# A change to a kernel

A Trainium2 kernel in Tile. Each change is traced through the code before it is run; then its result is given, and at the end why.

## The inputs

From the reference program:

~~~python
D_MODEL = 1024
BATCH = 1
SEQ = 512
DEPTH = 2
HEAD_DIM = 64
ROPE_THETA = 10000.0
NORM_EPS = 1e-6
QBLK = 128
A_HEADS = 8
A_KV_HEADS = 2
A_GROUP = A_HEADS // A_KV_HEADS
A_WIDTH = A_HEADS * HEAD_DIM
NSA_BRANCHES = 3
CMP_LEN = 32
CMP_STRIDE = 16
CMP_HIDDEN = 2 * HEAD_DIM
SEL_LEN = 64
SEL_TOPK = 16
A_WINDOW = 512
FORCED_SCORE = 1e4
B_HEADS = 8
B_KV_HEADS = 1
B_GROUP = B_HEADS // B_KV_HEADS
B_WIDTH = B_HEADS * HEAD_DIM
B_WINDOW = 128
C_WIDTH = 512
C_GROUP_CH = 16
C_GROUPS = C_WIDTH // C_GROUP_CH
C_STATE = 64
DT_MIN = 1e-3
DT_MAX = 1e-1
D_FF = 4 * D_MODEL
N_BRANCH = 3
IN_WIDTHS = (A_WIDTH, NSA_BRANCHES * 2 * A_KV_HEADS * HEAD_DIM, NSA_BRANCHES * A_HEADS, B_WIDTH, 2 * B_KV_HEADS * HEAD_DIM, C_WIDTH, N_BRANCH * D_MODEL)
IN_COLS = sum(IN_WIDTHS)
kernel_name = 'hybrid_nsa_swa_s5_block'
~~~

The reference program's inputs, by name, type and shape:

~~~text
x: float32 [1, 512, 1024]
positions: int32 [1, 512]
norm_mix: float32 [2, 1024]
w_in: float32 [2, 1024, 5528]
nsa_cmp_pos: float32 [2, 2, 32, 64]
nsa_cmp_w1: float32 [2, 2, 2048, 128]
nsa_cmp_w2: float32 [2, 2, 128, 64]
swa_sinks: float32 [2, 8]
s5_a_re: float32 [2, 32, 64]
s5_a_im: float32 [2, 32, 64]
s5_log_dt: float32 [2, 32]
s5_b_re: float32 [2, 32, 64, 16]
s5_b_im: float32 [2, 32, 64, 16]
s5_c_re: float32 [2, 32, 16, 64]
s5_c_im: float32 [2, 32, 16, 64]
s5_d: float32 [2, 512]
s5_glu_w: float32 [2, 512, 512]
s5_glu_b: float32 [2, 512]
w_branch_a: float32 [2, 512, 1024]
w_branch_b: float32 [2, 512, 1024]
w_branch_c: float32 [2, 512, 1024]
w_out: float32 [2, 1024, 1024]
norm_mlp: float32 [2, 1024]
w_mlp_up: float32 [2, 1024, 4096]
w_mlp_down: float32 [2, 4096, 1024]
norm_final: float32 [1024]
~~~

## The kernel

This version passes the check below. Parts that the changes do not touch are left out, as marked.

~~~python
import math
from contextlib import ExitStack, contextmanager
import numpy as np
import concourse.bass as bass
import concourse.tile as tile
from concourse import mybir
F32 = mybir.dt.float32
F32R = mybir.dt.float32r
AF = mybir.ActivationFunctionType
OP = mybir.AluOpType
AX = mybir.AxisListType
PSUM = bass.MemoryType.PSUM
DRAM = bass.MemoryType.DRAM
L, S, D = 2, 512, 1024
KT = D // 128
TT = S // 128
NEG = -1e38
STB = 0
# ... lines 19 to 24 stand in the diff
C_IF = 896
C_E = 928
C_SG = 944
C_NSG = 945
C_HPI = 946
C_N = 948
def constants():
    c = np.zeros((128, C_N), np.float32)
    p = np.arange(128)
    later = p[None, :] > p[:, None]
    c[:, C_MA + 384:C_MA + 512] = np.where(later, NEG, 0.0)
    c[:, C_MB:C_MB + 128] = np.where(later, 0.0, NEG)
    c[:, C_MB + 128:C_MB + 256] = np.where(later, NEG, 0.0)
    n = np.arange(32)
    for t in range(TT):
        ok = (16 * n[None, :] + 31 <= 128 * t + p[:, None]) & (n[None, :] < 31)
        c[:, C_MC + 32 * t:C_MC + 32 * t + 32] = np.where(ok, 0.0, NEG)
    c[:, C_IF:C_IF + 32] = (10000.0 ** (-np.arange(32) / 32.0)).astype(np.float32)[None, :]
    for h in range(16):
        c[112 + h, C_E + h] = 1.0
    c[:64, C_SG], c[64:, C_SG] = 1.0, -1.0
    c[:64, C_NSG], c[64:, C_NSG] = -1.0, 1.0
    c[:, C_HPI] = math.pi / 2
    return c
def bcast_rows(ap1d, n):
    return bass.AP(tensor=ap1d.tensor, offset=ap1d.offset, ap=[[0, 128], [1, n]])
class Trunk:
    def __init__(self, ctx, tc, I, out, layers=L, dbg=None):
        self.ctx, self.tc, self.nc, self.I, self.out, self.layers = ctx, tc, tc.nc, I, out, layers
        self.dbg = dbg or {}
        self.bg, self.turned = [], {}
        ent = ctx.enter_context
        self.cp = ent(tc.tile_pool(name="cp", bufs=1))
        self.wp = ent(tc.tile_pool(name="wp", bufs=3))
        self.hp = ent(tc.tile_pool(name="hp", bufs=1))
        self.dr = ent(tc.tile_pool(name="dr", bufs=1, space=DRAM))
    def dump(self, name, ap):
        if name in self.dbg:
            self.nc.sync.dma_start(self.dbg[name], ap)
    @contextmanager
    def after(self, pins):
        with ExitStack() as s:
            for i in pins:
                s.enter_context(self.tc.issue_after(i.ins))
            yield
    def spawn(self, gen, delay=1):
        item = [delay, gen]
        self.bg.append(item)
        return item
    def advance(self, item):
        try:
            item[0] = next(item[1]) or 1
        except StopIteration:
            self.bg.remove(item)
    def tick(self):
        for item in list(self.bg):
            item[0] -= 1
            if item[0] <= 0:
                self.advance(item)
    def drain(self, *items):
        for item in items or list(self.bg):
            while item in self.bg:
                self.advance(item)
    @contextmanager
    def banks(self, **bufs):
        with self.tc.tile_pool(name="ps", bufs=1, reuse_waits="tile", space=PSUM) as p:
            self.ps, self.nb = p, bufs
            yield
    def bank(self, tag):
        return self.ps.tile([128, 512], F32, name="b_" + tag, tag=tag, bufs=self.nb[tag])
    def raw(self, src, a, b):
        raw = self.wp.tile([128, a, b], F32, name="wr", tag="wr", bufs=2)
        self.nc.sync.dma_start(raw, src)
        return raw
    def piece(self, src, a, b, eng=None):
        if eng == "add" or eng == "fill" and self.early:
            return self.split_add(src, self.raw(src, a, b))
        return self.split(self.raw(src, a, b), None if eng == "fill" else eng)
    def split_add(self, src, raw):
        nc = self.nc
        hi = self.wp.tile(raw.shape, F32R, name="wh", tag="wh", bufs=3)
        lo = self.wp.tile(raw.shape, F32R, name="wl", tag="wl", bufs=3)
        nc.scalar.activation(lo, raw, AF.Copy, scale=-1.0)
        nc.scalar.copy(hi, raw)
        nc.gpsimd.dma_start(lo, src, accum_op=OP.add)
        return hi, lo
    def split(self, raw, eng=None):
        nc = self.nc
        hi = self.wp.tile(raw.shape, F32R, name="wh", tag="wh", bufs=3)
        lo = self.wp.tile(raw.shape, F32R, name="wl", tag="wl", bufs=3)
        nc.scalar.copy(hi, raw)
        (eng or nc.vector).tensor_tensor(lo, raw, hi.bitcast(F32), op=OP.subtract)
        return hi, lo
# ... lines 118 to 123 left out
    def setup(self):
# ... lines 125 to 135 left out
        nc.vector.memset(self.hpi, math.pi / 2)
    def reduce_angle(self, pool, ang, n, name):
        nc = self.nc
        k = pool.tile([128, n], F32, name=name + "_k")
        nc.vector.tensor_scalar(k, ang, 1.0 / (2 * math.pi), 12582912.0, op0=OP.mult, op1=OP.add)
        nc.vector.tensor_scalar(k, k, -12582912.0, None, op0=OP.add)
        c1 = 6.28125
        r2 = 2 * math.pi - c1
# ... lines 144 to 153 left out
    def rope_tables(self):
# ... lines 155 to 158 left out
        with self.tc.tile_pool(name="rt", bufs=1) as p:
            pi = p.tile([128, TT], mybir.dt.int32, name="posi")
            nc.sync.dma_start(pi, I["pos"])
            pf = p.tile([128, TT], F32, name="posf")
            nc.vector.tensor_copy(pf, pi)
# ... lines 164 to 205 left out
    def new_h(self):
        self.h = [self.hp.tile([128, KT, S], F32R, name=n, tag=n, bufs=1) for n in ("hh", "hl")]
# ... lines 208 to 231 left out
    def y_pool(self):
        self.yp_cm = self.tc.tile_pool(name="yp", bufs=1, side="right", reuse_waits="tile")
        self.yp = self.yp_cm.__enter__()
    def last_turn(self, tag):
        self.pins = [self.norm_turn(TT - 1, c, self.xlast[c], tag) for c in range(2)][1]
    def norm_turn(self, t, c, xg, tag):
# ... lines 238 to 243 left out
        return nc.scalar.copy(oh, b3), nc.vector.tensor_tensor(ol, b3, oh.bitcast(F32), op=OP.subtract)
    def first_norm(self, pa):
# ... lines 246 to 250 left out
        for t in range(TT):
# ... lines 252 to 255 left out
            elif t < 3:
                raw.append(self.raw(I["wkv01"][0, t - 1], 2, 512))
# ... lines 258 to 264 left out
        def gained(t):
            with self.after(self.pins):
# ... lines 267 to 269 left out
                xg.append([self.norm_half(t, c, r) for c in range(2)])
        def lead(t):
            if t < 2:
                with self.after([self.pow_done]):
                    pre.append(self.split(raw[t], nc.gpsimd))
# ... lines 275 to 277 left out
            if t == STB:
                with self.after(self.pins):
                    init.append(next(steps))
# ... lines 281 to 286 left out
        self.pins = [self.xg_done]
        gained(1)
        init, steps = [], self.s5_init(0, pa)
        with self.after([self.xg_done, self.sq_done]):
            next(steps)
        return lead, pre, init
    def s5_init(self, l, p):
        nc, I = self.nc, self.I
        V = nc.vector
        Q = nc.gpsimd
        self.r8 = self.cp.tile([128, 32], F32, name="r8", tag="r8", bufs=2)
        def t32(name):
            return p.tile([128, 32], F32, name=name)
        aa = p.tile([128, 2, 32], F32, name="s5a")
        Q.dma_start(aa, I["s5a"][l])
        dt = t32("dt")
        Q.dma_start(dt, bcast_rows(I["s5_log_dt"][l], 32))
        nc.scalar.activation(dt, dt, AF.Exp)
        ar, ai = aa[:, 0], aa[:, 1]
        mag, th, cs, sn = t32("mag"), t32("th"), t32("cs"), t32("sn")
        V.tensor_tensor(mag, dt, ar, op=OP.mult)
        nc.scalar.activation(mag, mag, AF.Exp)
        V.tensor_tensor(th, dt, ai, op=OP.mult)
        self.reduce_angle(p, th, 32, "s5")
        G3 = p.tile([128, 3, 6, 32], F32, name="G3", tag="gx", bufs=1)
        GA, GC, GS = (G3[:, i] for i in range(3))
        for k in range(6):
            V.tensor_scalar(GA[:, k], th, 8.0 * 2 ** k, None, op0=OP.mult)
        flat = [x.rearrange("p k g -> p (k g)") for x in (GA, GC, GS)]
        self.reduce_angle(p, flat[0], 192, "g8")
        yield
        self.sincos(p, th, 32, cs, sn, "s5")
        self.sincos(p, flat[0], 192, flat[1], flat[2], "g8")
        PR = p.tile([128, 9, 32], F32, name="PR")
        PI = p.tile([128, 9, 32], F32, name="PI")
        T1, T2 = (p.tile([128, 4, 32], F32, name=n) for n in ("T1", "T2"))
        def cmul(orr, oi, xr, xi, yr, yi, t1, t2, eng=V):
            eng.tensor_tensor(t1, xr, yr, op=OP.mult)
            eng.tensor_tensor(t2, xi, yi, op=OP.mult)
            eng.tensor_tensor(orr, t1, t2, op=OP.subtract)
            eng.tensor_tensor(t1, xr, yi, op=OP.mult)
            eng.tensor_tensor(t2, xi, yr, op=OP.mult)
            eng.tensor_tensor(oi, t1, t2, op=OP.add)
        V.memset(PR[:, 8], 1.0)
        V.memset(PI[:, 8], 0.0)
        V.tensor_tensor(PR[:, 7], mag, cs, op=OP.mult)
        V.tensor_tensor(PI[:, 7], mag, sn, op=OP.mult)
        cmul(PR[:, 6], PI[:, 6], PR[:, 7], PI[:, 7], PR[:, 7], PI[:, 7], T1[:, 0], T2[:, 0])
        b2 = [128, 2, 32]
        cmul(PR[:, 4:6], PI[:, 4:6], PR[:, 6:8], PI[:, 6:8], PR[:, 6:7].to_broadcast(b2), PI[:, 6:7].to_broadcast(b2),
             T1[:, 0:2], T2[:, 0:2])
        b4 = [128, 4, 32]
        cmul(PR[:, 0:4], PI[:, 0:4], PR[:, 4:8], PI[:, 4:8], PR[:, 4:5].to_broadcast(b4), PI[:, 4:5].to_broadcast(b4),
             T1, T2)
        V.tensor_tensor(mag, mag, mag, op=OP.mult)
        V.tensor_tensor(mag, mag, mag, op=OP.mult)
        V.tensor_tensor(self.r8, mag, mag, op=OP.mult)
        co_r, co_i, nr, dn, t1, t2 = (t32(n) for n in ("co_r", "co_i", "nr", "dn", "t1", "t2"))
        V.tensor_tensor(t1, ar, ar, op=OP.mult)
        V.tensor_tensor(t2, ai, ai, op=OP.mult)
        V.tensor_tensor(dn, t1, t2, op=OP.add)
        V.reciprocal(dn, dn)
        V.tensor_scalar(nr, PR[:, 7], -1.0, None, op0=OP.add)
        ni = PI[:, 7]
        V.tensor_tensor(t1, nr, ar, op=OP.mult)
        V.tensor_tensor(t2, ni, ai, op=OP.mult)
        V.tensor_tensor(t1, t1, t2, op=OP.add)
        V.tensor_tensor(co_r, t1, dn, op=OP.mult)
        V.tensor_tensor(t1, ni, ar, op=OP.mult)
        V.tensor_tensor(t2, nr, ai, op=OP.mult)
        V.tensor_tensor(t1, t1, t2, op=OP.subtract)
        V.tensor_tensor(co_i, t1, dn, op=OP.mult)
        yield PR, PI, co_r, co_i, GC, GS, T1, T2, cmul
    def s5_prep(self, l, init=None):
# ... lines 361 to 374 stand in the diff
                V.tensor_copy(s_[:, 1], GS[:, 3 * hl])
                for k in (1, 2):
                    n = 1 << k
                    bs = [128, n, 32]
# ... lines 379 to 385 stand in the diff
                ed = p.tile([128, 8, 16], F32, name="ed", bufs=nl)
                LQ.dma_start(ed, bcast_rows(I["s5_d"][l, q * 128:(q + 1) * 128], 128).rearrange("p (g h) -> p g h", g=8))
                loaded.append((bc, ed))
            LQ = nc.sync
            ZI = p.tile([128, 8, 144], F32, name="ZI")
            nc.scalar.copy(ZI[:, :, 0:128], self.ident[:, None, :].to_broadcast([128, 8, 128]))
            load(0)
            pins.close()
            yield PD[1]
            for q in range(4):
                pins.enter_context(self.after(self.pins))
                gs = slice(8 * q, 8 * q + 8)
                kd = self.dr.tile([16, 15, 8, 16], F32, name=f"kd{l}{q}")
                win_d = self.dr.tile([128, 8, 128], F32, name=f"win{l}{q}")
# ... lines 400 to 405 stand in the diff
                V.tensor_scalar(Y2, Y2, self.nsg, None, op0=OP.mult)
                V.tensor_scalar(ZI[:, :, 128:144], Z1, self.sg, None, op0=OP.mult)
                sh = [128, 8, 16]
                cr_b = co_r[:, gs, None].to_broadcast(sh)
                ci_b = co_i[:, gs, None].to_broadcast(sh)
                XX = p.tile([128, 576], F32, name="XX", tag="gx", bufs=1)[:, 0:512].rearrange("p (a b g h) -> p a b g h", a=2, b=2, g=8)
                X, TX = XX[:, 0], XX[:, 1]
                V.tensor_tensor(X[:, 0], Y1, cr_b, op=OP.mult)
                V.tensor_tensor(TX[:, 0], Y2, ci_b, op=OP.mult)
                V.tensor_tensor(X[:, 1], Y2, cr_b, op=OP.mult)
                V.tensor_tensor(TX[:, 1], Y1, ci_b, op=OP.mult)
                V.tensor_tensor(X[:, 0], X[:, 0], TX[:, 0], op=OP.add)
# ... lines 418 to 450 stand in the diff
                    bk = self.bank("t")
                    for i in range(n):
                        nc.tensor.matmul(bk[:, i * 144:(i + 1) * 144], wp_[:, g0 + i].rearrange("p s h -> p (s h)"), ZI[:, g0 + i], start=True, stop=True)
                    b3 = bk[:, 0:144 * n].rearrange("p (g c) -> p g c", g=n)
                    gn = slice(g0, g0 + n)
                    nc.scalar.copy(wi[:, gn], b3[:, :, 0:128])
                    V.tensor_tensor(ed[:, gn], ed[:, gn], b3[:, :, 128:144], op=OP.add)
# ... lines 458 to 465 stand in the diff
        part = lambda a, kt, ts: a[kt][:, ts] if isinstance(a, list) else a[:, kt, ts]
        banks = [self.bank("mm") for _ in range(TT)]
        ws = {}
        order = [(kp, t) for kp in range(4) for t in range(TT)]
        if lead:
            order[0:2 * TT] = [(kp, t) for a in (0, 2) for kp in range(2) for t in (a, a + 1)]
        for kp, t in order:
            if lead and kp == 0:
                lead(t)
            if kp < len(pre):
                ws[kp] = pre[kp]
            if kp not in ws:
                with self.after(self.turned[0] if lead and kp < 2 else []):
                    ws[kp] = self.piece(src[kp], 2, n, None if lead else eng)
            w = ws[kp]
            ts = slice(t, S, TT) if stride else slice(t * 128, (t + 1) * 128)
            for a, b in ((hh, 0), (hl, 0), (hh, 1)):
                for k in range(2):
                    kt = 2 * kp + k
                    nc.tensor.matmul(banks[t][:, 0:n], part(a, kt, ts), w[b][:, k], start=kt == 0 and b == 0 and a is hh, stop=kt == KT - 1 and b == 1)
            self.tick()
        for t in range(TT):
            evac(t, banks[t])
    def resident(self, pool, src, n=4):
        nc = self.nc
        hi, lo = [], []
        for kp in range(n):
            raw = self.wp.tile([128, 2, 512], F32, name="wr", tag="wr", bufs=2)
            nc.sync.dma_start(raw, src[kp])
            for k in range(2):
                h = pool.tile([128, 512], F32R, name="ah", tag="ah", bufs=self.nres)
                o = pool.tile([128, 512], F32R, name="al", tag="al", bufs=self.nres)
                nc.scalar.copy(h, raw[:, k])
                nc.vector.tensor_tensor(o, raw[:, k], h.bitcast(F32), op=OP.subtract)
                hi.append(h)
                lo.append(o)
        return hi, lo
    def add_x(self, t, c, bank):
        o = self.x[t][:, c * 512:(c + 1) * 512]
        self.nc.vector.tensor_tensor(o, bank, o, op=OP.add)
    def rope(self, pool, ps, t, out, shape):
        nc = self.nc
        n = int(np.prod(shape))
        a = pool.tile([128, *shape, 2, 32], F32, name="ropa", tag="ropa", bufs=1)
        b = pool.tile([128, *shape, 2, 32], F32, name="ropb", tag="ropb", bufs=1)
        for i in range(shape[0]) if len(shape) > 1 else [None]:
            pi, ai, bi = (ps, a, b) if i is None else (ps[:, i], a[:, i], b[:, i])
            p4 = pi.rearrange("p h (two i) -> p h two i", two=2)
            bs = [128, shape[-1], 2, 32]
            nc.vector.tensor_tensor(ai, p4, self.rcos[:, t, None].to_broadcast(bs), op=OP.mult)
            nc.vector.tensor_tensor(bi, p4[:, :, ::-1, :], self.rsin[:, t, None].to_broadcast(bs), op=OP.mult)
        names = " ".join("abc"[:len(shape)])
        a2, b2 = (x.rearrange(f"p {names} two i -> p ({names}) (two i)") for x in (a, b))
        nc.vector.tensor_tensor(out, a2, b2, op=OP.add)
    def mixing(self, l, h):
        tc = self.tc
# ... lines 522 to 531 stand in the diff
                    if l == 0:
                        pa = pool("pa")
                        *start, init = self.first_norm(pa.__enter__())
                    else:
                        start = [lambda t: t == TT - 1 and self.last_turn("y")]
                    self.project_init(l, pj)
                    if l == 0:
                        self.spawn(self.s5_prep(0, init), PD[0])
                    self.project_kv01(l, h, pj, *start)
                    self.project_kv2(l, h, pj)
                    self.project_qb(l, h, pj)
                    self.project_qa(l, h, pj)
# ... lines 544 to 555 stand in the diff
                self.scan_branch(l, h, p, fill, ya, ga, merged)
            with self.banks(mm=8):
                return self.w_out(l)
    def scan_branch(self, l, h, p, fill, ya, ga, merged):
        self.s5_u(l, h, p)
        z = [p.tile([128, 4, S], F32R, name=n, tag=n) for n in ("zh", "zl")]
        scan = self.spawn(self.s5(l, z, p), 2)
        for _ in fill:
            self.tick()
        for _ in self.merge(l, 0, ya, merged, ga):
            self.tick()
        gc, yc = [], None
        for ct in range(KT):
            if scan not in self.bg and yc is None:
                yc = self.glu(l, z, p)
            for _ in self.gate_tile(l, 2, ct, h, gc):
                self.tick()
        self.drain()
        yc = yc or self.glu(l, z, p)
        self.dump(f"yc{l}", yc[0].bitcast(F32))
        self.m = [], []
        for _ in self.merge(l, 2, yc, merged, gc):
            pass
    def q_pools(self, right, pool):
        merged = right.enter_context(pool("mp")).tile([128, KT, S], F32, name="merged")
        self.qp = right.enter_context(pool("qp"))
        return merged
    def s5_u(self, l, h, p):
        u = []
        def evac_u(s, b):
            if s == 0:
                u.append(p.tile([128, 2048], F32, name="u").rearrange("p (g s h) -> p g s h", g=32, s=4))
            self.nc.scalar.copy(u[0][:, :, s, :], b.rearrange("p (g h) -> p g h", g=32))
        self.proj_tok(h, self.I["wu"][l], 512, evac_u, stride=True, eng="add" if l == 0 else None)
        self.u = u[0]
    def s5(self, l, z, p):
        q = [self.s5_quarter(l, i, z, p) for i in range(4)]
        next(q[0])
        yield 2
        next(q[0])
        yield 3
        for i in range(1, 4):
            next(q[i])
            yield 2
            next(q[i - 1])
            yield 3
            next(q[i - 1], None)
            next(q[i])
            yield 3
        yield 3
        next(q[3])
        yield 3
        next(q[3], None)
    def s5_quarter(self, l, q, z, p):
        nc = self.nc
        V = nc.vector
        zh, zl = z
        kd, win_d, m_d, cs_d = self.s5d[q]
        win = p.tile([128, 8, 128], F32, name="win", bufs=1)
        tp = p.tile([128, 8, 8, 16], F32, name="tp", bufs=1)
        cst = p.tile([128, 2, 8, 64], F32, name="cst", bufs=1)
        nc.gpsimd.dma_start(win, win_d)
        nc.gpsimd.dma_start(cst, cs_d)
        win_k = bass.AP(tensor=kd.tensor, offset=kd.offset, ap=[[128, 8], [1920, 16], [1, 1024]])
        nc.gpsimd.dma_start(tp.rearrange("p s g h -> p (s g h)"), win_k)
        cosT, sinS = cst[:, 0], cst[:, 1]
        U = p.tile([128, 8, 64], F32, name="U", bufs=2)
        b = self.bank("t")
        for i in range(4):
            nc.tensor.transpose(b[:, i * 128:(i + 1) * 128], self.u[:, 8 * q + 2 * i:8 * q + 2 * i + 2], self.ident)
        b5 = b.rearrange("p (i c two) -> p i c two", i=4, two=2)
        for par in range(2):
            for hb in range(2):
                f = nc.scalar.copy
                f(U[64 * hb:64 * hb + 64, par::2, :], b5[64 * par:64 * par + 64, :, :, hb])
        yield
        mt = p.tile([128, 8, 128], F32, name="mt", bufs=1)
        nc.gpsimd.dma_start(mt, m_d)
# ... lines 634 to 643 left out
        V.tensor_tensor(A, b13, cosT, op=OP.mult)
        V.tensor_tensor(B, B, sinS, op=OP.mult)
        V.tensor_tensor(A, A, B, op=OP.add)
        for g in range(8):
            r = self.r8[:, 8 * q + g:8 * q + g + 1].to_broadcast([128, 64])
# ... lines 649 to 667 left out
        self.z_done = V.tensor_tensor(zl[:, q], t1, zh[:, q].bitcast(F32), op=OP.subtract)
    def glu(self, l, z, p):
        nc, I = self.nc, self.I
        V = nc.vector
# ... lines 672 to 677 left out
        for cp_ in range(2):
            w = self.piece(I["wglu"][l, cp_], 8, 128)
            for ci in range(2):
                ct = 2 * cp_ + ci
                banks.append(self.bank("mm"))
                for kt in range(4):
                    self.mm3(banks[ct], (w[0][:, 4 * ci + kt], w[1][:, 4 * ci + kt]), (zh[:, kt], zl[:, kt]), kt == 0, kt == 3)
        for ct in range(4):
# ... lines 686 to 694 left out
            V.scalar_tensor_tensor(ol, src, 0.5, oh.bitcast(F32), op0=OP.mult, op1=OP.subtract)
        return zh, zl
    def fill(self, l, h, yb, merged, ga):
        for ct in range(KT):
# ... lines 699 to 701 left out
        yield from self.merge(l, 1, yb, merged, eng="fill")
        for ct in range(KT):
            while self.q_free <= ct:
                yield 0
            yield from self.gate_tile(l, 0, ct, h, ga, "fill")
    def gate(self, l, br, ct, h, eng):
        w = self.piece(self.I["wg"][l, br, ct], 8, 128, eng)
        b = self.bank("mm")
        for kt in range(KT):
            self.mm3(b, (w[0][:, kt], w[1][:, kt]), (h[0][:, kt], h[1][:, kt]), kt == 0, kt == KT - 1)
# ... lines 712 to 714 left out
    def gate_first(self, l, br, ct, h, merged, eng=None):
        b = yield from self.gate(l, br, ct, h, eng)
        self.nc.scalar.activation(merged[:, ct], b, AF.Tanh, scale=0.5)
    def gate_tile(self, l, br, ct, h, out, eng=None):
        t = self.qp.tile([128, S], F32, name=f"gt{ct}", tag="q", bufs=8)
        b = yield from self.gate(l, br, ct, h, eng)
        self.nc.scalar.activation(t, b, AF.Tanh, scale=0.5)
        out.append(t)
    def merge(self, l, br, y, merged, gates=None, eng=None):
        nc, I = self.nc, self.I
        for cp_ in range(4):
            w2 = self.piece(I["wp"][l, br, cp_], 8, 128, eng)
            for ci in range(2):
# ... lines 728 to 739 left out
                if br == 2:
# ... lines 741 to 745 left out
                    nc.vector.scalar_tensor_tensor(ml, merged[:, ct], 0.5, mh.bitcast(F32), op0=OP.mult, op1=OP.subtract)
                    self.m[0].append(mh)
                    self.m[1].append(ml)
    def attend_out(self, pool, bank, y, hts, t):
# ... lines 750 to 759 left out
        nc.vector.tensor_tensor(ol, y32, oh.bitcast(F32), op=OP.subtract)
    def q_stack(self, pool, q4):
        nc = self.nc
        qd = pool.tile([128, 4, 2, 64], F32, name="qd", tag="qd", bufs=2)
        nc.scalar.copy(qd, q4[:, :, None, :].to_broadcast([128, 4, 2, 64]))
        b = self.bank("q")
        for i in range(4):
            nc.tensor.transpose(b[:, i * 128:(i + 1) * 128], qd[:, i].rearrange("p two d -> p (two d)"), self.ident)
# ... lines 768 to 771 left out
        nc.vector.tensor_tensor(ql, b3, qh.bitcast(F32), op=OP.subtract)
        return qh, ql
    def v_split(self, out, ps):
        nc = self.nc
        nc.scalar.copy(out[:, :, 0:64], ps)
        nc.vector.tensor_tensor(out[:, :, 64:128], ps, out[:, :, 0:64].bitcast(F32), op=OP.subtract)
    def p_parts(self, pool, blocks, rows=None):
# ... lines 779 to 784 left out
        if rows is not None:
            nc.vector.tensor_tensor(ph[rows:128], b[rows:128], ph[rows:128].bitcast(F32), op=OP.subtract)
            return ph
        pl = pool.tile([128, 512], F32R, name="ptl", tag="ptl", bufs=2)
        nc.vector.tensor_tensor(pl, b, ph.bitcast(F32), op=OP.subtract)
# ... lines 790 to 816 left out
    def k_parts(self, k, b, t, n=2):
# ... lines 818 to 821 left out
        for h in range(n):
            self.nc.vector.tensor_tensor(o[h][r[1 - h]], b[r[h]], o[h][r[h]].bitcast(F32), op=OP.subtract)
    def project_kv2(self, l, h, p):
        nc = self.nc
        kds = []
        def evac(t, b):
# ... lines 828 to 836 left out
            kds.append(kd)
# ... lines 838 to 843 left out
        self.proj_tok(h, self.I["wkv2"][l], 408, evac, eng="add" if l == 0 else None)
        self.spawn(turn(), 6)
    def project_kv01(self, l, h, p, lead=None, pre=()):
# ... lines 847 to 855 left out
        def evac(t, b):
# ... lines 857 to 862 left out
            kds.append((kd, v0))
# ... lines 864 to 872 left out
        self.proj_tok(h, self.I["wkv01"][l], 512, evac, eng="add" if l == 0 else None, lead=lead, pre=pre)
        self.cmp = self.spawn(turn(), 2)
    def project_qb(self, l, h, p):
        self.proj_tok(h, self.I["wqb"][l], 512, self.evac_q(p, "qb"), eng="add" if l == 0 else None)
    def project_qa(self, l, h, p):
        self.proj_tok(h, self.I["wqa"][l], 512, self.evac_q(p, "qa"))
    def compress(self, l, p):
        nc, I, ck = self.nc, self.I, self.ck
        V = nc.vector
# ... lines 882 to 885 left out
        for j in range(2):
            bh = self.bank("y")
            w1s = []
            def load(w):
                w1 = p.tile([128, 2, 128], F32, name="cw1", tag="cw1", bufs=4)
                nc.sync.dma_start(w1, I["cw1"][l, j, w // 2][:, 2 * (w % 2):2 * (w % 2) + 2])
                w1s.append(w1)
# ... lines 893 to 913 left out
            if j == 0:
# ... lines 915 to 917 left out
                V.tensor_tensor(self.kcst[64:128], bo3[64:128], self.kcst[64:128].bitcast(F32), op=OP.subtract)
            else:
                hd = p.tile([128, 2, 4, 32], F32, name="chd", tag="chd", bufs=1)
                V.tensor_copy(hd, hid[:, :, None, :].to_broadcast([128, 2, 4, 32]))
# ... lines 922 to 926 left out
                for r in (32, 96):
                    o = self.vcst[r:r + 32, :, 0:64]
                    V.tensor_tensor(o, bo3[r:r + 32], o.bitcast(F32), op=OP.subtract)
    def b_parts(self, l, p, yb, t, hg):
        nc = self.nc
        V = nc.vector
        nk = 1 if t == 0 else 2
        P = []
        def scores():
# ... lines 936 to 940 left out
            for i2 in range(2):
                b = self.bank("s")
                Pt = p.tile([128, 2, 256], F32, name="bP", tag="P", bufs=NP)
                P.append(Pt)
# ... lines 945 to 955 left out
            V.tensor_tensor(es, sk, mx, op=OP.subtract)
# ... lines 957 to 967 left out
        def product():
            by = self.bank("y")
            todo = []
            for kb in range(nk):
                ph, pl = self.p_parts(p, [P[i // 2][:, i % 2, kb * 128:kb * 128 + 128] for i in range(4)])
                todo.append((self.vb[:, t + 1 - nk + kb], ph, pl))
                yield 0.6, 0.43
                yield from self.av(by, todo, kb == nk - 1)
            self.attend_out(p, by, yb, 2 * hg, t)
# ... lines 977 to 991 left out
    def a_parts(self, l, p, ya, t, kvh, br):
        nc = self.nc
        V = nc.vector
# ... lines 995 to 1007 left out
        def compressed_scores():
# ... lines 1009 to 1014 left out
            V.scalar_tensor_tensor(u["Pc"], bc[:, 0:128].rearrange("p (h n) -> p h n", h=4), 0.125, mc[:, None].to_broadcast(sh), op0=OP.mult, op1=OP.add)
            yield 0.2, 0.86
        def compressed():
# ... lines 1018 to 1021 left out
            V.tensor_tensor(Pc, Pc, nm[:, 0, :, None].to_broadcast(sh), op=OP.add)
# ... lines 1023 to 1027 left out
            V.tensor_tensor(Pc, Pc, den[:, 0, :, None].to_broadcast(sh), op=OP.mult)
            Pd = p.tile([128, 4, 4, 32], F32, name="aPd", tag="aPd", bufs=1)
            nc.scalar.copy(Pd, Pc[:, :, None, :].to_broadcast([128, 4, 4, 32]))
            u["Pd"] = Pd
        def scores():
            if br == 1:
                u["q"] = self.q_stack(p, self.qa[t][:, 4 * kvh:4 * kvh + 4])
                yield 0.6, 0.43
                m = p.tile([128, 3, 3, 4], F32, name="am", tag="am", bufs=2)
                u["mx"], u["nm"], u["den"] = (m[:, i] for i in range(3))
                u["g"] = self.gates[:, t].rearrange("p (b k i) -> p b k i", b=3, k=2)[:, :, kvh]
                u["Pc"] = p.tile([128, 4, 32], F32, name="aPc", tag="aPc", bufs=2)
                if not joint:
                    yield from compressed_scores()
                    yield from compressed()
            q, g, mx, nm, den = (u[k] for k in ("q", "g", "mx", "nm", "den"))
            for i in range(4):
                b = self.bank("s")
                kk = self.k[br][:, kvh, 0:128 * nk]
                if joint:
                    kk = self.kc1[:, kvh, 0:32 + 128 * nk]
                o = b[:, 0:kk.shape[1]]
                nc.tensor.matmul(o, q[0][:, i], kk, start=True, stop=False)
                nc.tensor.matmul(o, q[1][:, i], kk, start=False, stop=True)
                if joint:
                    V.scalar_tensor_tensor(u["Pc"][:, i], o[:, 0:32], 0.125, mc, op0=OP.mult, op1=OP.add)
                    o = o[:, 32:]
                Pt = p.tile([128, S], F32, name="aP", tag="P", bufs=NP)
                P.append(Pt)
                V.tensor_tensor_reduce(Pt[:, 0:128 * nk], o, self.maskA[:, 512 - 128 * nk:512], scale=0.125, scalar=-1e30,
                                       op0=OP.add, op1=OP.max, accum_out=mx[:, br, i:i + 1])
                yield 0.1 + 0.13 * nk, 0.107 * max(2, nk)
            if joint:
                yield from compressed()
            neg_max(br)
            for i in range(4):
                w = P[i][:, 0:128 * nk]
                nc.scalar.activation(w, w, AF.Exp, bias=nm[:, br, i:i + 1], accum_out=den[:, br, i:i + 1])
            yield 0.1, 0
            inverse(br)
            for i in range(4):
                w = P[i][:, 0:128 * nk]
                V.tensor_scalar(w, w, den[:, br, i:i + 1], g[:, br, i:i + 1], op0=OP.mult, op1=OP.mult)
            yield 0.5 + 0.3 * nk, 0
        def product():
            todo = []
            if br == 1:
                u["by"] = self.bank("y")
                pc = self.p_parts(p, [u["Pd"][:, i].rearrange("p r n -> p (r n)") for i in range(4)], rows=64)
                todo.append((self.vcst[:, kvh], pc, None))
                yield 0.6, 0.43
            else:
                todo = u["todo"]
            u["todo"] = todo
            for kb in range(nk):
                ph, pl = self.p_parts(p, [P[i][:, kb * 128:kb * 128 + 128] for i in range(4)])
                todo.append((self.v[br][:, kvh, kb], ph, pl))
                yield 0.6, 0.43
                yield from self.av(u["by"], todo, br == 2 and kb == nk - 1)
            if br == 2:
                self.attend_out(p, u["by"], ya, 2 * kvh, t)
                yield 1.0, 0
        return scores, product
    def attention(self, l, p, yb, yp, fill):
        nc = self.nc
        self.sk = p.tile([128, 8], F32, name="sk")
        nc.sync.dma_start(self.sk, bcast_rows(self.I["swa_sinks"][l], 8))
        ya = [None, None]
        self.started = False
        debt = 0.0
        def step(gen):
            nonlocal debt
            r = next(gen, None)
            if r is None:
                return False
            debt += 1.15 * r[0] - r[1]
# ... lines 1104 to 1109 stand in the diff
            return True
        def units():
            for t in range(TT):
                for hg in range(2):
                    yield False, *self.b_parts(l, p, yb, t, hg)
            for t in range(TT):
                for kvh in range(2):
                    for br in (1, 2):
                        if ya[0] is None:
                            ya[:] = [yp.tile([128, 4, S], F32R, name=n, tag=tg) for n, tg in (("yah", "yh"), ("yal", "yl"))]
                        sc, pr = self.a_parts(l, p, ya, t, kvh, br)
                        yield True, sc(), pr()
        prev, self.b_done, was_a = iter(()), False, False
        self.q_free = 0
        left = TT * 6
        self.early = True
        for is_a, sc, pr in units():
            self.b_done = was_a
            if is_a:
                self.q_free = 4 + (4 * TT + 1 - left) // 4
            left -= 1
            self.early = left > 2
            a = b = True
            while a or b:
                a = a and step(sc)
                b = b and step(prev)
# ... lines 1136 to 1142 stand in the diff
        self.xp = self.tc.tile_pool(name="xp", bufs=1, reuse_waits="tile")
        xp = self.xp.__enter__()
        self.x = [xp.tile([128, D], F32, name=f"x{t}") for t in range(TT)]
        for t in range(TT):
            src = I["x"][t * 128:(t + 1) * 128] if l == 0 else self.xd[t]
            nc.sync.dma_start(self.x[t], src)
        with self.tc.tile_pool(name="mhl", bufs=1, reuse_waits="tile") as p:
            self.norm_begin(p, I["norm_mlp"][l])
            mh, ml = self.m
            def evac(t, b):
                self.add_x(t, 0, b)
                self.norm_sum(t, 0)
            self.proj_tok(self.m, I["wo"][l, 0], 512, evac)
            self.nres = 8
            wh, wl = self.resident(p, I["wo"][l, 1])
            h = self.new_h()
            for t in range(TT):
                b = self.bank("mm")
                ts = slice(t * 128, (t + 1) * 128)
                def mm(o, a, z):
                    for kt in range(KT):
                        self.mm3(o, (mh[kt][:, ts], ml[kt][:, ts]), (wh[kt][:, a:z], wl[kt][:, a:z]), kt == 0, kt == KT - 1)
                mm(b, 0, 512)
                if t:
                    self.norm_T(t - 1)
                self.add_x(t, 1, b)
                self.norm_sum(t, 1)
            self.norm_last(xp.tile([128, 2, 512], F32, name="xgl"))
        self.dump(f"xm{l}", self.x[0])
        return h
    def mlp(self, l, h):
        nc, I, tc = self.nc, self.I, self.tc
        last = l == self.layers - 1
        low = None if last else "add"
        with tc.tile_pool(name="mlp", bufs=1, reuse_waits="tile") as p, self.banks(mm=7, t=1):
            prep = iter(()) if last else self.s5_prep(l + 1)
            steps = ((0, 2), (0, 5), (1, 1), (1, 3), (1, 6), (2, 1), (2, 3), (2, 6), (3, 1), (3, 3))
            later = []
            for fc in range(4):
                act = []
                for f in range(8):
                    if (fc, f) in steps:
                        next(prep, None)
                    if not later:
                        two = (f, f + 1) if (fc, f) == (0, 0) else (f,)
                        parts = [(self.piece(I["wup"][l, fc * 8 + g], 8, 128, low), self.bank("mm")) for g in two]
                        for a, z in ((0, S - 128), (S - 128, S)) if len(two) > 1 else ((0, S),):
                            for w, b in parts:
                                for kt in range(KT):
                                    if z < S and b is parts[1][1] and kt == 3:
                                        self.last_turn("t")
                                    self.mm3(b[:, a:z], (w[0][:, kt], w[1][:, kt]), (h[0][:, kt, a:z], h[1][:, kt, a:z]), kt == 0, kt == KT - 1)
                        later = [b for w, b in parts]
                    b = later.pop(0)
                    r = p.tile([128, S], F32, name="rel", tag="rel", bufs=3)
                    ah = p.tile([128, S], F32R, name="ah", tag="ah", bufs=16)
                    al = p.tile([128, S], F32R, name="al", tag="al", bufs=16)
                    nc.scalar.activation(r, b, AF.Relu)
                    nc.vector.tensor_tensor(r, b, r, op=OP.mult)
                    self.pins = (nc.scalar.copy(ah, r), nc.vector.tensor_tensor(al, r, ah.bitcast(F32), op=OP.subtract))
                    act.append((ah, al))
                for cc in range(2):
                    if fc == 3 and cc == 1:
                        break
                    banks = [self.bank("mm") for _ in range(TT)]
                    for kp in range(4):
                        w = self.piece(I["wdn"][l, fc, cc, kp], 2, 512, low)
                        for t in range(TT):
                            for k in range(2):
                                f = 2 * kp + k
                                ts = slice(t * 128, (t + 1) * 128)
                                self.mm3(banks[t], (act[f][0][:, ts], act[f][1][:, ts]), (w[0][:, k], w[1][:, k]), f == 0, f == 7)
                    if fc == 3:
                        nrm = self.tc.tile_pool(name="nrm", bufs=1, reuse_waits="tile")
# ... lines 1217 to 1248 left out
            if not last:
                self.y_pool()
                self.norm_last(self.yp.tile([128, 4, S], F32, name="xgl", tag="yh"))
# ... lines 1252 to 1261 left out
def layout(inp):
    f = np.ascontiguousarray
    g = {k: np.asarray(v) for k, v in inp.items()}
    w = g["w_in"].reshape(L, KT, 128, -1)
# ... lines 1266 to 1274 left out
    o["wg"] = f(w[..., 2456:].reshape(L, KT, 128, 3, 8, 128).transpose(0, 3, 4, 2, 1, 5))
# ... lines 1276 to 1279 left out
    o["wup"] = f(g["w_mlp_up"].reshape(L, KT, 128, 32, 128).transpose(0, 3, 2, 1, 4))
# ... lines 1281 to 1308 left out
~~~

## The check

Each version is built for the chip and then run in the instruction-level simulator with its race detector on. The run must end, and the outputs must be finite and agree with the reference within bounds. A version can fail by a data race, a semaphore race, a deadlock, NaN or inf, wrong values, a read of memory that it has not written, or a refusal by the build. The simulator fills memory that was never written with NaN and refuses most reads of bytes that still belong to an earlier tile. Tile gives a tile its slot at its first write; tiles of one tag take their slots in the order in which the code first writes them, while other ready work may be reordered; a deadlock over slots is found when the kernel is built.

## Change 1, to the kernel above

~~~diff
--- before.py
+++ after.py
@@ -19,6 +19,7 @@
 PD = 9, 16, 7
 NP = 8
 EPS = 1e-6
+LOG = []
 C_MA = 0
 C_MB = 512
 C_MC = 768
@@ -361,14 +362,15 @@
         nc, I, tc = self.nc, self.I, self.tc
         self.s5d = []
         nb = 2 if l else 1
+        acc = l == 0
         V = nc.vector
         pins = ExitStack()
         with tc.tile_pool(name="prep", bufs=1, side="right", reuse_waits="tile") as p:
             pins.enter_context(self.after(self.pins))
             PR, PI, co_r, co_i, GC, GS, T1, T2, cmul = init[0] if init else list(self.s5_init(l, p))[1]
-            PH = p.tile([128, 2, 2, 8, 32], F32, name="PH")
+            PH = p.tile([128, 2, 2, 32, 8], F32, name="PH")
             for hl in range(2):
-                c_, s_ = PH[:, 0, hl], PH[:, 1, hl]
+                c_, s_ = (PH[:, x, hl].rearrange("p g a -> p a g") for x in range(2))
                 V.memset(c_[:, 0], 1.0)
                 V.memset(s_[:, 0], 0.0)
                 V.tensor_copy(c_[:, 1], GC[:, 3 * hl])
@@ -379,7 +381,13 @@
                     gc, gsn = (x[:, 3 * hl + k:3 * hl + k + 1].to_broadcast(bs) for x in (GC, GS))
                     cmul(c_[:, n:2 * n], s_[:, n:2 * n], c_[:, 0:n], s_[:, 0:n], gc, gsn, T1[:, 0:n], T2[:, 0:n])
             V.tensor_scalar(PH[:, 1], PH[:, 1], self.sg, None, op0=OP.mult)
+            if acc:
+                PN = p.tile([128, 32, 8], F32, name="PN")
+                V.tensor_scalar(PN, PH[:, 1, 1], -1.0, None, op0=OP.mult)
+                NI = p.tile([128, 9, 32], F32, name="NI")
+                V.tensor_scalar(NI, PI, -1.0, None, op0=OP.mult)
             loaded, nl = [], 2
+            put = lambda: None
             def load(q):
                 bc = p.tile([128, 4, 8, 16], F32, name="bc", bufs=nl)
                 LQ.dma_start(bc, I["s5bc"][l, q])
@@ -400,6 +408,7 @@
                 m_d = self.dr.tile([128, 8, 128], F32, name=f"md{l}{q}")
                 cs_d = self.dr.tile([128, 2, 8, 64], F32, name=f"cs{l}{q}")
                 self.s5d.append((kd, win_d, m_d, cs_d))
+                put()
                 nc.gpsimd.dma_start(kd[:, 8:15].rearrange("h a g b -> h a (g b)"), self.c[0:16, None, C_MA:C_MA + 128].to_broadcast([16, 7, 128]))
                 bc, ed = loaded.pop(0)
                 Y1, Y2, Z1, Z2 = (bc[:, i] for i in range(4))
@@ -418,33 +427,47 @@
                 V.tensor_tensor(X[:, 1], X[:, 1], TX[:, 1], op=OP.subtract)
                 s4 = [128, 8, 8, 16]
                 def powers(u, e0, name, sign=OP.add):
-                    o = p.tile([128, 8, 8, 16], F32, name=name, tag="pw", bufs=2)
-                    tm = p.tile([128, 8, 8, 16], F32, name=name + "t", tag="pw", bufs=2)
-                    pr, pi = (x[:, e0:e0 + 8, gs].rearrange("p e g -> p g e")[:, :, :, None].to_broadcast(s4) for x in (PR, PI))
+                    o = p.tile([128, 8, 8, 16], F32, name=name, tag="pw", bufs=4 if acc else 2)
+                    tm = p.tile([128, 8, 8, 16], F32, name=name + "t", tag="pw", bufs=4 if acc else 2)
+                    im = NI if acc and sign == OP.subtract else PI
+                    pr, pi = (x[:, e0:e0 + 8, gs].rearrange("p e g -> p g e")[:, :, :, None].to_broadcast(s4) for x in (PR, im))
                     u1, u2 = (x[:, :, None, :].to_broadcast(s4) for x in u)
                     V.tensor_tensor(o, u1, pr, op=OP.mult)
                     V.tensor_tensor(tm, u2, pi, op=OP.mult)
-                    V.tensor_tensor(o, o, tm, op=sign)
+                    if acc:
+                        nc.gpsimd.dma_start(o, tm, accum_op=OP.add)
+                    else:
+                        V.tensor_tensor(o, o, tm, op=sign)
                     return o
                 wp_ = powers((X[:, 0], X[:, 1]), 1, "wpn")
                 E = p.tile([128, 2, 8, 8, 8], F32, name="E", tag="E", bufs=nb)
-                Et = p.tile([128, 8, 8, 8], F32, name="Et", bufs=nb)
+                Et = p.tile([128, 2, 8, 8, 8] if acc else [128, 8, 8, 8], F32, name="Et", bufs=nb)
                 eng = V
                 se = [128, 8, 8, 8]
-                hr, hi = (PH[:, x, 1, :, gs].rearrange("p a g -> p g a")[:, :, :, None].to_broadcast(se) for x in range(2))
-                lr, li = (PH[:, x, 0, :, gs].rearrange("p b g -> p g b")[:, :, None, :].to_broadcast(se) for x in range(2))
+                hr, hi = (PH[:, x, 1, gs][:, :, :, None].to_broadcast(se) for x in range(2))
+                lr, li = (PH[:, x, 0, gs][:, :, None, :].to_broadcast(se) for x in range(2))
                 eng.tensor_tensor(E[:, 0], hr, lr, op=OP.mult)
-                eng.tensor_tensor(Et, hi, li, op=OP.mult)
-                eng.tensor_tensor(E[:, 0], E[:, 0], Et, op=OP.subtract)
                 eng.tensor_tensor(E[:, 1], hr, li, op=OP.mult)
-                eng.tensor_tensor(Et, hi, lr, op=OP.mult)
-                eng.tensor_tensor(E[:, 1], E[:, 1], Et, op=OP.add)
-                nc.gpsimd.dma_start(cs_d, E.rearrange("p two g a b -> p two g (a b)"))
+                if acc:
+                    eng.tensor_tensor(Et[:, 0], PN[:, gs][:, :, :, None].to_broadcast(se), li, op=OP.mult)
+                    eng.tensor_tensor(Et[:, 1], hi, lr, op=OP.mult)
+                    nc.gpsimd.dma_start(E, Et, accum_op=OP.add)
+                else:
+                    eng.tensor_tensor(Et, hi, li, op=OP.mult)
+                    eng.tensor_tensor(E[:, 0], E[:, 0], Et, op=OP.subtract)
+                    eng.tensor_tensor(Et, hi, lr, op=OP.mult)
+                    eng.tensor_tensor(E[:, 1], E[:, 1], Et, op=OP.add)
+                def put(cs_d=cs_d, E=E):
+                    nc.gpsimd.dma_start(cs_d, E.rearrange("p two g a b -> p two g (a b)"))
+                if not acc:
+                    put()
                 V.tensor_tensor(ed, ed, self.c[:, None, C_E:C_E + 16].to_broadcast(sh), op=OP.mult)
                 pins.close()
                 if q < 3:
                     load(q + 1)
                 yield PD[2]
+                if acc:
+                    put()
                 wi = p.tile([128, 8, 128], F32, name="wi", bufs=1)
                 for g0 in (0, 3, 6):
                     n = min(3, 8 - g0)
@@ -458,8 +481,15 @@
                 nc.sync.dma_start(bass.AP(tensor=kd.tensor, offset=kd.offset, ap=[[128, 8], [1920, 16], [1, 128]]), ed.rearrange("p g h -> p (g h)"))
                 nc.scalar.dma_start(win_d, wi)
                 mo = powers((ZI[:, :, 128:144], Z2), 0, "mo", OP.subtract)
-                nc.gpsimd.dma_start(m_d, mo.rearrange("p g s h -> p g (s h)"))
+                def put(m_d=m_d, mo=mo):
+                    nc.gpsimd.dma_start(m_d, mo.rearrange("p g s h -> p g (s h)"))
+                if not acc:
+                    put()
+                    put = lambda: None
                 yield 1
+            if acc:
+                yield PD[2]
+                put()
     def proj_tok(self, h, src, n, evac, stride=False, eng=None, lead=None, pre=()):
         nc = self.nc
         hh, hl = h
@@ -522,10 +552,8 @@
         with ExitStack() as right:
             def pool(name, side="right"):
                 return tc.tile_pool(name=name, bufs=1, side=side, reuse_waits="tile")
-            if l == 0:
-                self.y_pool()
-            right.push(self.yp_cm)
-            yp = self.yp
+            if l:
+                right.push(self.yp_cm)
             with pool("qkv", "left") as self.qkv:
                 with pool("pj", "left") as pj, self.banks(mm=4, s=1, t=1, y=2):
                     merged = self.q_pools(right, pool)
@@ -544,12 +572,14 @@
                     self.drain()
                     if l == 0:
                         pa.__exit__(None, None, None)
+                        self.y_pool()
+                        right.push(self.yp_cm)
                 self.ybp = right.enter_context(pool("ybp"))
                 yb = [self.ybp.tile([128, 4, S], F32R, name=n, tag=n) for n in ("ybh", "ybl")]
                 with pool("att", "left") as p, self.banks(mm=2, s=2, t=2, q=1, y=1):
                     ga = []
                     fill = self.fill(l, h, yb, merged, ga)
-                    ya = self.attention(l, p, yb, yp, fill)
+                    ya = self.attention(l, p, yb, self.yp, fill)
                     self.dump(f"yb{l}", yb[0].bitcast(F32))
                     self.dump(f"ya{l}", ya[0].bitcast(F32))
             with pool("post", "left") as p, self.banks(mm=4, s=1, t=1, y=2):
@@ -1104,6 +1134,7 @@
             while debt > 2.0:
                 g = next(fill, None)
                 if not g:
+                    LOG.append(left)
                     debt = 0.0
                     break
                 debt -= g
@@ -1136,7 +1167,7 @@
             prev, was_a = pr, is_a
         while step(prev):
             pass
-        self.q_free = KT
+        self.q_free = KT; print("ATTEND", l, left, [round(x,1) for x in LOG])
         return ya
     def w_out(self, l):
         nc, I = self.nc, self.I
~~~

### Trace

1. Hunks in order.
- `LOG = []`: a module list.
- `acc = l == 0`; `PH` goes from `[128, 2, 2, 8, 32]` to `[128, 2, 2, 32, 8]`, and `c_`, `s_` become rearranged views.
- New tiles `PN` [128,32,8] and `NI` [128,9,32] when `acc`; `put = lambda: None`.
- `put()` at the head of each quarter.
- `powers`: tag `pw` gets 4 slots when `acc`, `NI` replaces `PI` for subtraction, and the final add becomes an accumulating DMA on the gpsimd queue. `Et` doubles; `E` is finished by one accumulating DMA. The store to `cs_d` moves behind `yield PD[2]`.
- The store to `m_d` moves to the next quarter's head; after the loop there is one more yield and `put()`.
- `mixing`: at l=0 the `yp` pool opens after `pa` closes instead of first.
- `attention` takes `self.yp`; logging in `step`; a print.

2. Does the new `PH` layout keep its indices? `PH[:, x, hl]` is [128, 32, 8], and `rearrange("p g a -> p a g")` gives [128, 8, 32], so `c_[:, 0]` and `c_[:, n:2 * n]` have the old shapes with element step 8 along g. The steps stay inside a partition, dim 0 alone picks partitions, and the addresses are fp32 aligned. Writes cover a=0 (memset), a=1 (copy), then n=2 and n=4 fill 2:4 and 4:8. All 8 powers for both `hl` are therefore written before `V.tensor_scalar(PH[:, 1], ...)`. The reader `PH[:, x, 1, gs][:, :, :, None]` is [128, g, a, 1], as the old rearrange produced; `lr, li` give [128, g, 1, b]. Same values.

3. Is the algebra of `E` kept? The old code had E0 = hr*lr - hi*li and E1 = hr*li + hi*lr. The new code puts hr*lr and hr*li into E. `PN` is `PH[:, 1, 1]` times -1, taken after the `sg` scaling, which is exactly -hi. Et0 is therefore -hi*li, and Et1 = hi*lr. `dma_start(E, Et, accum_op=OP.add)` has equal shapes [128,2,8,8,8], fp32 on both sides, all elements written first. Each DVE operand is at most 4-D. In `else`, `Et` is 4-D and `E[:, 1]`'s first product moved earlier, before `Et` is rewritten; nothing overlaps. Closes.

4. Is the subtraction in `powers` kept? `mo` calls with e0=0 and `OP.subtract`: `im = NI`, so `tm` = -u2*pi, and adding matches. `wpn` uses `PI` and add. At l=1 `acc` is false, so `im` is `PI` and `op=sign` still subtracts. `NI` reads all nine rows of `PI`: row 8 memset, row 7 multiplied, rows 6, 4:6 and 0:4 from `cmul`, all in `s5_init` before its last yield. Written before read.

5. Is the accumulating DMA legal? The Trainium skill's DMA page ties accumulate to the GpSimd queue, and these are issued with `nc.gpsimd.dma_start`. Source and destination are SBUF fp32, with no cast and no PSUM. 1024 elements per partition is the size of the kernel's own `split_add` with a 2x512 tile. Destinations are whole tiles, with no element named twice. The 5-D `E` is one contiguous run of 1024 per partition; whether the builder folds it is not printed, a small doubt that the contiguous layout answers as far as the text can.

6. Can another access to `o` or `E` meet the accumulate? The same page warns that an accumulate reads and later writes with nothing holding the bytes, so a completion wait is needed on each side. Before it: two vector writes into `o`/`tm`, tracked by Tile as RAW and WAW. After it: for `wp_` the matmul `wp_[:, g0 + i]`; for `mo` the store to `m_d`; for `E` the store to `cs_d`. The two stores sit on the same gpsimd queue, whose order alone would not protect them. They are ordinary tile accesses outside any critical section, so Tile emits the semaphore wait for the RAW on the DMA's completion. Closes.

7. Does `put` hold the right tiles? All assignments are in the body of `s5_prep`, one local name; defaults bind `cs_d=cs_d, E=E` and `m_d=m_d, mo=mo`.
- q=0: the head calls the lambda; after `yield PD[2]`, `put()` stores E0 into cs0; then it becomes the `mo` store.
- q=1: the head stores mo0 into md0, then the cycle repeats.
- q=3: the head stores mo2; cs3 after the yield; after the loop `yield PD[2]` and `put()` store mo3.
At l=1 both stores run at once and `put` is reset to the no-op. Every DRAM tile is written once before `s5_quarter` reads `win_d, m_d, cs_d`.

8. Can the delayed stores deadlock over slots? Tag `pw` at l=0 has 4 slots: each quarter first writes wpn o, wpn tm, mo o, mo tm, in that order. At q=1 the slots come free behind accesses traced earlier: wpn's o of q=0 was last read by the q=0 matmuls, and mo's o of q=0 by mo0's store at the head of q=1, before mo1's first write. `E` has nb=1: E of q=1 waits for the cs0 store, traced in q=0 after its yield. `Et` waits on the accumulate traced in q=0. Each wait points backward in the code, and the gpsimd queue meets the store before the later accumulate. No cycle.

9. Does the generator still finish in time? Spawned with 9, its ticks are 9, 25, 32, 33, 40, 41, 48, 49, 56, 57, 64. The four projections after the spawn give 64 ticks, and `self.drain()` finishes any rest. This precedes `pa.__exit__`, so `prep` closes above `pa`, and `PR`/`PI`, which sit in `pa`, stay live. At l=1 the yields are PD[1] plus two per quarter, 9 in all; ten `steps` in `mlp` still reach the end. The extra yield is under `if acc`.

10. Does the moved `yp` pool break a stack or a read? At l=0 the right side is now mp, qp, pa, prep; after prep and pa close, yp, then ybp. `ExitStack` unwinds ybp, yp, qp, mp: last in, first out. At l=1 `yp` was opened in `mlp` by `self.y_pool()` and is pushed first, as before. The first printed use at l=0 is `yp.tile` in `attention`, after `self.y_pool()`. Some lines of `first_norm` are left out; in the printed ones none of its tiles is seen to come from `yp`. `yah`/`yal` may lie on bytes of `pa` or `prep`, and `reuse_waits="tile"` makes their writers wait for users traced earlier.

11. Is space safe? At l=0 prep gains two more 4 KiB `pw` slots (8192 bytes), `Et` 2048, `PN` 1024 and `NI` 1152: 12416 bytes per partition. In that phase `yp`, two 8192-byte tiles, is absent, 16384 bytes less. In the attention phase the set of pools is what it was. No net growth.

12. Logging: `step` reads `left` as a closure variable assigned before the first `step`; `LOG` holds ints, `round(x,1)` accepts them, and `left` is defined at the print. No instruction is emitted, and `debt` handling is unchanged.

13. Weighing: no fault is met. The riskiest new access is the delayed store of `mo` after an accumulating DMA on its own queue; it is closed by Tile's tracked dependency and by `put()` standing at the head of the next quarter, before `mo` is written again. What remains is the unseen part of `first_norm` and the builder's view of the 5-D accumulate. The forecast is that the version passes.

Verdict before the run: it passes the check (chance of passing: 83 in 100).

### Result

The version passed the check.

## Why change 1 passed

A near version produced NaN or inf:

~~~text
NonfiniteError: md00_762 has 131072 nan elements, 100%
~~~

From that version to this one:

~~~diff
--- before.py
+++ after.py
@@ -20,4 +20,5 @@
 NP = 8
 EPS = 1e-6
+LOG = []
 C_MA = 0
 C_MB = 512
@@ -457,5 +458,5 @@
                     eng.tensor_tensor(Et, hi, lr, op=OP.mult)
                     eng.tensor_tensor(E[:, 1], E[:, 1], Et, op=OP.add)
-                def put():
+                def put(cs_d=cs_d, E=E):
                     nc.gpsimd.dma_start(cs_d, E.rearrange("p two g a b -> p two g (a b)"))
                 if not acc:
@@ -481,5 +482,5 @@
                 nc.scalar.dma_start(win_d, wi)
                 mo = powers((ZI[:, :, 128:144], Z2), 0, "mo", OP.subtract)
-                def put():
+                def put(m_d=m_d, mo=mo):
                     nc.gpsimd.dma_start(m_d, mo.rearrange("p g s h -> p g (s h)"))
                 if not acc:
@@ -1134,4 +1135,5 @@
                 g = next(fill, None)
                 if not g:
+                    LOG.append(left)
                     debt = 0.0
                     break
@@ -1166,5 +1168,5 @@
         while step(prev):
             pass
-        self.q_free = KT
+        self.q_free = KT; print("ATTEND", l, left, [round(x,1) for x in LOG])
         return ya
     def w_out(self, l):
~~~

The easiest place to break is the delayed store of `mo`. In each quarter `m_d = self.dr.tile(...)` gives the name a new tile, and only afterwards does the head's `put()` issue the previous quarter's store. `def put(m_d=m_d, mo=mo):` fixes both values when the function is made, so at the head of q=1 the store still goes to md00. `mo` itself is rebound only later in the quarter.

The near version had `def put():`, which looks the names up at the call. By Python's scoping, read from the code, mo0 then went into md01, mo1 into md02, mo2 into md03, and after the loop mo3 into md03 again. Nothing wrote md00. `md00_762 has 131072 nan elements, 100%` fits: 128·8·128 = 131072, the whole of `m_d` for layer 0, quarter 0, still carrying the fill of unwritten memory. `nc.gpsimd.dma_start(mt, m_d)` in `s5_quarter` reads it.

The `cs_d` store needs its defaults less: its `put()` runs in the same quarter, before `cs_d` or `E` is rebound.

The accumulating DMAs are issued by `nc.gpsimd`, as the Trainium skill's DMA page requires. Their operands are ordinary tiles, so Tile's dependency tracking orders the vector writes before them and the matmuls or stores after them.

The trace in hindsight. The forecast was right. Step 7 decided it: "defaults bind `cs_d=cs_d, E=E` and `m_d=m_d, mo=mo`", with the quarters then run correctly. Step 13 credits the closing of the `mo` store to the tracked dependency and the place of `put()`, while the near version shows the bound default to be what decides its destination.

One phrase in step 7 is false: "Every DRAM tile is written once". `kd` gets two printed writes, `kd[:, 8:15]` and the later store from `ed`; `win_d`, `m_d` and `cs_d` get one each.

The pass settles the builder's handling of the 5-D accumulate (step 5) and the moved `yp` pool, for which step 10 could not see the left-out lines of `first_norm`. It settles nothing about the chip, which was not run.

To carry over. When a store is deferred in a function made inside a loop, check whether any name it uses is rebound before the call, and whether the values were bound when the function was made.
